# A change to a kernel

A Trainium2 kernel in Tile. Each change is traced through the code before it is run; then its result is given, and at the end why.

## The inputs

From the reference program:

~~~python
D_MODEL = 1024
BATCH = 1
SEQ = 2048
DEPTH = 2
N_A_LAYERS = DEPTH // 2
N_B_LAYERS = DEPTH - N_A_LAYERS
SSM_EXPAND = 2
D_INNER = SSM_EXPAND * D_MODEL
SSM_HEAD_DIM = 64
SSM_HEADS = D_INNER // SSM_HEAD_DIM
SSM_GROUPS = 4
SSM_STATE = 128
CONV_WIDTH = 4
CHUNK = 256
CONV_DIM = D_INNER + 2 * SSM_GROUPS * SSM_STATE
SSM_IN_DIM = D_INNER + CONV_DIM + SSM_HEADS
MLA_HEADS = 16
QK_NOPE = 64
QK_ROPE = 32
V_HEAD = 64
Q_LORA = 384
KV_LORA = 256
ROPE_BASE = 10000.0
Q_BLOCK = 128
MLA_IN_DIM = Q_LORA + MLA_HEADS * V_HEAD
EPS = 1e-6
kernel_name = "yoco_mamba2_mla_hybrid"
~~~

The reference program's inputs, by name, type and shape:

~~~text
x: float32 [1, 2048, 1024]
positions: int32 [1, 2048]
g_pre: float32 [2, 1024]
ssm_w_in: float32 [1, 1024, 5152]
ssm_conv_w: float32 [1, 4, 3072]
ssm_conv_b: float32 [1, 3072]
ssm_dt_bias: float32 [1, 32]
ssm_A_log: float32 [1, 32]
ssm_D: float32 [1, 32]
ssm_g_out: float32 [1, 2048]
ssm_w_out: float32 [1, 2048, 1024]
kv_g_in: float32 [1024]
kv_w_down: float32 [1024, 288]
kv_g_latent: float32 [256]
kv_w_up: float32 [256, 2048]
mla_w_in: float32 [1, 1024, 1408]
mla_g_q: float32 [1, 384]
mla_w_uq: float32 [1, 384, 1536]
mla_w_out: float32 [1, 1024, 1024]
g_final: float32 [1024]
~~~

## The kernel

This version passes the check below. Parts that the changes do not touch are left out, as marked.

~~~python
from contextlib import ExitStack
import numpy as np
import concourse.bass as bass
import concourse.tile as tile
from concourse import mybir
from concourse._compat import with_exitstack
F32 = mybir.dt.float32
F32R = mybir.dt.float32r
BF16 = mybir.dt.bfloat16
I32 = mybir.dt.int32
AF = mybir.ActivationFunctionType
ALU = mybir.AluOpType
AX = mybir.AxisListType
PSUM = bass.MemoryType.PSUM
DRAM = bass.MemoryType.DRAM
P = 128
T = 2048
D = 1024
DI = 2048
G = 4
H = 32
NH = 16
EPS = 1e-6
TB = 512
NB = T // TB
KD = D // P
NEG = -1.0e30
WRAW = 3
WSP = 7
NHT = 7
NP = 44
LAG = 20
DEPTH = 2
CREDIT = {1: ("TV",), 2: ("", "TVTV"), 3: ("", "TV", "TVTV"), 4: ("", "TV", "", "TVTVTV")}
MAGIC = 12582912.0
TWO_PI = 6.283185307179586
PI_LO = 3.1415925
INV = [
# ... lines 39 to 44 left out
class Net:
    def __init__(self, tc, a):
        self.tc, self.nc, self.a = tc, tc.nc, a
        self.n = 0
        self.lag = 4
    def name(self, s):
        self.n += 1
        return f"{s}_{self.n}"
    def t(self, pool, tag, shape, dt=F32, bufs=None):
        return pool.tile(shape, dt, name=self.name(tag), tag=tag, bufs=bufs)
    def mm3(self, out, l_hi, l_lo, r_hi, r_lo, start, stop):
        mm = self.nc.tensor.matmul
        mm(out, l_hi, r_hi, start=start, stop=False)
        mm(out, l_hi, r_lo, start=False, stop=False)
        mm(out, l_lo, r_hi, start=False, stop=stop)
    def split(self, hi, lo, src, scale=None):
        nc = self.nc
        if scale is None:
            nc.scalar.activation(hi, src, AF.Copy)
            nc.vector.tensor_tensor(lo, src, hi.bitcast(F32), ALU.subtract)
        else:
            nc.scalar.activation(hi, src, AF.Copy, scale=scale)
            nc.vector.scalar_tensor_tensor(lo, src, scale, hi.bitcast(F32), ALU.mult, ALU.subtract)
    def wunit(self, src, n, scale=None):
        raw = self.t(self.wp, "wraw", [P, TB], bufs=WRAW)
        self.nc.sync.dma_start(raw[:, :n], src)
        w = self.t(self.wp, "wsp", [P, 2, TB], F32R, bufs=WSP)
        self.split(w[:, 0, :n], w[:, 1, :n], raw[:, :n], scale)
        return w
    def rsqrt(self, pool, ms, n):
        v = self.nc.vector
        x = self.t(pool, "rsx", [P, 4])[:, :n]
        v.tensor_scalar(x, ms, EPS, None, ALU.add)
        b = self.t(pool, "rsb", [P, 4], I32)[:, :n]
        v.tensor_scalar(b, x.bitcast(I32), 1, None, ALU.logical_shift_right)
        y = self.t(pool, "rsy", [P, 4], bufs=6)[:, :n]
        v.tensor_scalar(y.bitcast(I32), b, -1, 0x5F3759DF, ALU.mult, ALU.add)
        for _ in range(3):
            s = self.t(pool, "rss", [P, 4])[:, :n]
            v.tensor_tensor(s, y, y, ALU.mult)
            q = self.t(pool, "rsq", [P, 4])[:, :n]
            v.scalar_tensor_tensor(q, x, -0.5, s, ALU.mult, ALU.mult)
            y2 = self.t(pool, "rsy", [P, 4], bufs=6)[:, :n]
            v.scalar_tensor_tensor(y2, q, 1.5, y, ALU.add, ALU.mult)
            y = y2
        return y
    def rows_rms(self, tiles, junk, width):
        nc = self.nc
        ms = self.t(self.sm, "ms", [P, 4])
        for i, (x, j) in enumerate(zip(tiles, junk)):
            nc.scalar.activation(j, x, AF.Square, scale=float(width) ** -0.5,
                                 accum_out=ms[:, i:i + 1])
        return self.rsqrt(self.sm, ms[:, :len(tiles)], len(tiles))
    def transposed(self, tiles, k, tag="tr"):
        ps = self.t(self.pp, tag, [P, TB])
        for i, x in enumerate(tiles):
            self.nc.tensor.transpose(ps[:, i * P:(i + 1) * P], x[:, k * P:(k + 1) * P], self.ident)
        return ps
    def constants(self, cp):
        nc, a = self.nc, self.a
        self.ident = cp.tile([P, P], F32, name="ident")
        self.triu = cp.tile([P, P], F32, name="triu")
        nc.sync.dma_start(self.ident, a["c_ident"])
        nc.sync.dma_start(self.triu, a["c_triu"])
    def mamba(self, ctx):
        tc, nc, a = self.tc, self.nc, self.a
        cp = ctx.enter_context(tc.tile_pool(name="fc", bufs=1))
        self.wp = ctx.enter_context(tc.tile_pool(name="wp", bufs=4))
        self.sp = ctx.enter_context(tc.tile_pool(name="sp", bufs=2))
        self.sm = ctx.enter_context(tc.tile_pool(name="sm", bufs=4))
        self.pp = ctx.enter_context(tc.tile_pool(name="pp", bufs=2, space=PSUM))
        self.fd = ctx.enter_context(tc.tile_pool(name="fd", bufs=2, space=DRAM))
        def const(name, shape, src):
            t = cp.tile(shape, F32, name=name)
            nc.sync.dma_start(t, src)
            return t
        self.ones = cp.tile([P, P], F32, name="ones")
        nc.vector.memset(self.ones, 1.0)
        self.g0 = const("g0", [P, KD], a["g_pre0"])
        self.go = const("go", [P, 16], a["ssm_g_out"])
        cw = const("cw", [P, 24 * 4], a["conv_w"])
        cb = const("cb", [P, 24], a["conv_b"])
        self.cw = cp.tile([P, 24 * 4], F32, name="cwh")
        self.cb = cp.tile([P, 24], F32, name="cbh")
        nc.vector.tensor_scalar(self.cw, cw, 0.5, None, ALU.mult)
        nc.vector.tensor_scalar(self.cb, cb, 0.5, None, ALU.mult)
        self.dtb = const("dtb", [P, H], a["ssm_dt_bias"].partition_broadcast(P))
        self.ea = const("ea", [P, H], a["ssm_A_log"].partition_broadcast(P))
        nc.scalar.activation(self.ea, self.ea, AF.Exp)
        self.Dsk = const("Dsk", [P, H], a["ssm_D"].partition_broadcast(P))
        self.halo = cp.tile([P, 24, 3], F32, name="halo")
        nc.vector.memset(self.halo, 0.0)
        wdt = self.t(self.wp, "wraw", [P, TB], bufs=WRAW)
        nc.sync.dma_start(wdt[:, :KD * H].rearrange("p (k c) -> p k c", k=KD),
                          a["ssm_w_in"][:, DI + 3072:].rearrange("(k p) c -> p k c", p=P))
        self.wdt = cp.tile([P, 2, KD * H], F32R, name="wdt")
        self.split(self.wdt[:, 0, :], self.wdt[:, 1, :], wdt[:, :KD * H])
        self.state = [None] * G
        self.xT, self.dtv, self.conv, self.sz, self.yT, self.rr, self.hs = {}, {}, {}, {}, {}, {}, {}
        items = [(b, g) for b in range(NB) for g in range(G)]
        for part in (self.prep(0), self.steps(0), self.xbc(0, 0), self.zgate(0, 0)):
            for _ in part:
                pass
        for n, (b, g) in enumerate(items):
            parts, total = [], 0
            if n:
                parts.append(self.outp(*items[n - 1]))
                total += 8
            if n + 1 < len(items):
                if g == G - 1:
                    parts += [self.prep(b + 1), self.steps(b + 1)]
                    total += 5
                parts += [self.xbc(*items[n + 1]), self.zgate(*items[n + 1])]
                total += 24
            scan, done, step = self.ssd(b, g), 0, 0
            for part in parts:
                for _ in part:
                    step += 1
                    while done * total < 12 * step and done < 12:
                        next(scan, None)
                        done += 1
            for _ in scan:
                pass
        for _ in self.outp(*items[-1]):
            pass
    def prep(self, b):
        nc = self.nc
        xT = [self.t(self.sp, "xT", [P, 2, TB], F32R, bufs=9) for _ in range(KD)]
        for half in range(2):
            t0 = b * TB + half * 256
            xs = [self.t(self.sp, "h", [P, D], bufs=NHT) for _ in range(2)]
            for i in range(2):
                nc.sync.dma_start(xs[i], self.a["x"][t0 + i * P:t0 + (i + 1) * P, :])
            r = self.rows_rms(xs, [self.t(self.sp, "big", [P, D], bufs=2) for _ in xs], D)
            for i in range(2):
                nc.vector.tensor_scalar(xs[i], xs[i], r[:, i:i + 1], None, ALU.mult)
            cols = slice(half * 256, half * 256 + 256)
            for k in range(KD):
                ps = self.transposed(xs, k)
                self.split(xT[k][:, 0, cols], xT[k][:, 1, cols], ps[:, :256], self.g0[:, k:k + 1])
                if k % 4 == 3:
                    yield
        self.xT[b] = xT
    def xbc(self, b, g):
        nc, w_in, xT = self.nc, self.a["ssm_w_in"], self.xT[b]
        outs = []
        for chans, tag, bufs in (([16 + g, 20 + g], "BC", 4), ([4 * g + j for j in range(4)], "xs", 8)):
            banks = [self.t(self.pp, "mm", [P, TB], bufs=4) for _ in chans]
            for k in range(KD):
                rows = slice(k * P, (k + 1) * P)
                if tag == "BC":
                    raw = self.t(self.wp, "wraw", [P, TB], bufs=WRAW)
                    both = w_in[rows, DI + DI:DI + DI + 1024].rearrange("p (n q c) -> p n q c", n=2, q=G)
                    nc.sync.dma_start(raw[:, :256].rearrange("p (n c) -> p n c", n=2),
                                      both[:, :, g, :])
                    w = self.t(self.wp, "wsp", [P, 2, TB], F32R, bufs=WSP)
                    self.split(w[:, 0, :256], w[:, 1, :256], raw[:, :256])
                else:
                    w = self.wunit(w_in[rows, DI + g * 512:DI + (g + 1) * 512], 512)
                for i in range(len(chans)):
                    s = slice(i * P, (i + 1) * P)
                    self.mm3(banks[i], w[:, 0, s], w[:, 1, s], xT[k][:, 0, :], xT[k][:, 1, :],
                             k == 0, k == KD - 1)
                yield
            for i, ch in enumerate(chans):
                raw = self.t(self.sp, "craw", [P, TB + 3], bufs=2)
                nc.gpsimd.tensor_copy(raw[:, 0:3], self.halo[:, ch, :])
                nc.scalar.activation(raw[:, 3:], banks[i], AF.Copy)
                nc.gpsimd.tensor_copy(self.halo[:, ch, :], raw[:, TB:TB + 3])
                acc = self.t(self.sp, "cacc", [P, TB], bufs=2)
                wk = [self.cw[:, 4 * ch + k:4 * ch + k + 1] for k in range(4)]
                nc.scalar.activation(acc, raw[:, 0:TB], AF.Identity, scale=wk[0], bias=self.cb[:, ch:ch + 1])
                for k in range(1, 4):
                    nc.vector.scalar_tensor_tensor(acc, raw[:, k:k + TB], wk[k], acc, ALU.mult, ALU.add)
                o = self.t(self.sp, tag, [P, TB], bufs=bufs)
                nc.scalar.activation(o, acc, AF.Tanh)
                nc.vector.scalar_tensor_tensor(o, o, 1.0, acc, ALU.add, ALU.mult)
                outs.append(o)
        self.conv[b, g] = outs
    def zgate(self, b, g):
        nc, xT = self.nc, self.xT[b]
        banks = [self.t(self.pp, "mm", [P, TB], bufs=4) for _ in range(4)]
        for k in range(KD):
            w = self.wunit(self.a["ssm_w_in"][k * P:(k + 1) * P, g * 512:(g + 1) * 512], 512)
            for i in range(4):
                s = slice(i * P, (i + 1) * P)
                self.mm3(banks[i], xT[k][:, 0, s], xT[k][:, 1, s], w[:, 0, :], w[:, 1, :],
                         k == 0, k == KD - 1)
            yield
        out = []
        for i in range(4):
            sz = self.t(self.sp, "sz", [P, TB], bufs=5)
            nc.scalar.activation(sz, banks[i], AF.Tanh, scale=0.5)
            nc.vector.scalar_tensor_tensor(sz, sz, 1.0, banks[i], ALU.add, ALU.mult)
            out.append(sz)
        self.sz[b, g] = out
    def outp(self, b, g):
        nc, a, t0 = self.nc, self.a, b * TB
        if g == 0:
            self.hs[b] = [self.t(self.sp, "h", [P, D], bufs=NHT) for _ in range(4)]
            for i in range(4):
                nc.sync.dma_start(self.hs[b][i], a["x"][t0 + i * P:t0 + (i + 1) * P, :])
        hs, yT, rr = self.hs[b], self.yT.pop((b, g)), self.rr.pop((b, g))
        for n in range(2):
            banks = [self.t(self.pp, "mm", [P, TB], bufs=4) for _ in range(4)]
            for j in range(4):
                r0 = g * 512 + j * P
                w = self.wunit(a["ssm_w_out"][r0:r0 + P, n * 512:(n + 1) * 512], 512,
                               self.go[:, 4 * g + j:4 * g + j + 1])
                for i in range(4):
                    self.mm3(banks[i], yT[i][:, 0, j, :], yT[i][:, 1, j, :], w[:, 0, :], w[:, 1, :],
                             j == 0, j == 3)
                if j < 3:
                    yield
            for i in range(4):
                hv = hs[i][:, n * 512:(n + 1) * 512]
                nc.vector.scalar_tensor_tensor(hv, banks[i], rr[:, i:i + 1], hv, ALU.mult, ALU.add)
            yield
        if g == G - 1:
            for i in range(4):
                nc.sync.dma_start(self.h_d[t0 + i * P:t0 + (i + 1) * P, :], hs[i])
                if "dbg_h" in a:
                    nc.sync.dma_start(a["dbg_h"][t0 + i * P:t0 + (i + 1) * P, :], hs[i])
    def steps(self, b):
        nc, v, xT = self.nc, self.nc.vector, self.xT[b]
        ps = self.t(self.pp, "tr", [P, TB])
        for k in range(KD):
            h = slice(k * H, (k + 1) * H)
            self.mm3(ps[0:H, :], self.wdt[:, 0, h], self.wdt[:, 1, h], xT[k][:, 0, :], xT[k][:, 1, :],
                     k == 0, k == KD - 1)
        wk = [self.t(self.sp, "big", [P, D], bufs=2) for _ in range(2)]
        rt = wk[1][0:H, 512:1024]
        nc.scalar.activation(rt, ps[0:H, :], AF.Copy)
        ps = self.t(self.pp, "tr", [P, TB])
        for c in range(4):
            nc.tensor.transpose(ps[:, c * H:(c + 1) * H], rt[:, c * P:(c + 1) * P], self.ident[0:H, 0:H])
        raw, e, q, p, dA, cT = (wk[0][:, n * P:n * P + P] for n in range(6))
        def tmp(tag):
            return self.t(self.sp, tag, [P, P])
        def b4(x):
            return x.unsqueeze(1).to_broadcast([P, 4, H])
        def v4(x):
            return x.rearrange("p (c h) -> p c h", c=4)
        v.tensor_tensor(v4(raw), v4(ps[:, :P]), b4(self.dtb), ALU.add)
        v.scalar_tensor_tensor(e, raw, -1.0, raw, ALU.mult, ALU.max)
        nc.scalar.activation(e, e, AF.Exp, scale=-1.0)
        v.tensor_scalar(q, e, 2.0, None, ALU.add)
        v.reciprocal(q, q)
        v.tensor_tensor(e, e, q, ALU.mult)
        v.tensor_tensor(q, e, e, ALU.mult)
        v.tensor_scalar(p, q, 2.0 / 17, 2.0 / 15, ALU.mult, ALU.add)
        for n in (13, 11, 9, 7, 5, 3, 1):
            v.tensor_tensor(p, p, q, ALU.mult)
            v.tensor_scalar(p, p, 2.0 / n, None, ALU.add)
        v.tensor_tensor(p, p, e, ALU.mult)
        dt = tmp("d_dt")
        v.scalar_tensor_tensor(dt, raw, 0.0, p, ALU.max, ALU.add)
        v.tensor_tensor(v4(dA), v4(dt), b4(self.ea), ALU.mult)
        ps = self.t(self.pp, "tr", [P, TB])
        nc.tensor.matmul(ps[:, 0:P], self.triu, dA, start=True, stop=True)
        nc.tensor.matmul(ps[:, P:2 * P], self.ones, dA, start=True, stop=True)
        nc.tensor.matmul(ps[:, 2 * P:3 * P], dA, self.triu, start=True, stop=True)
        cum, ecum, dec, wend = tmp("d_cum"), tmp("d_ecum"), tmp("d_dec"), tmp("d_wend")
        nc.scalar.activation(cum, ps[:, 0:P], AF.Copy)
        nc.scalar.activation(ecum, cum, AF.Exp, scale=-1.0)
        nc.scalar.activation(dec, ps[:, P:2 * P], AF.Exp, scale=-1.0)
        v.tensor_tensor(wend, ps[:, P:2 * P], cum, ALU.subtract)
        nc.scalar.activation(wend, wend, AF.Exp, scale=-1.0)
        v.tensor_tensor(wend, wend, dt, ALU.mult)
        v.tensor_copy(cT, ps[:, 2 * P:3 * P])
        d = self.fd.tile([P, P], F32, name=self.name("cumT"), tag="cumT")
        nc.sync.dma_start(d, cT)
        self.dtv[b] = dt, cum, ecum, dec, wend, d
        yield
    def ssd(self, b, g):
        nc, v, act = self.nc, self.nc.vector, self.nc.scalar.activation
        dt, cum, ecum, dec, wend, cumT = self.dtv[b]
        BT, CT, *xs = self.conv.pop((b, g))
        szs = self.sz.pop((b, g))
        ms = self.t(self.sm, "ms", [P, 4])
        self.yT[b, g] = []
        def v8(x):
            return x.rearrange("p (h d) -> p h d", h=8)
        for c in range(4):
            s = slice(c * P, (c + 1) * P)
            h0 = c * H + g * 8
            def heads(x):
                return x[:, h0:h0 + 8].unsqueeze(2).to_broadcast([P, 8, 64])
            first = b == 0 and c == 0
            last = b == NB - 1 and c == 3
            E = self.t(self.sp, "big", [P, D], bufs=2).rearrange("p (h t) -> p h t", h=8)
            nc.sync.dma_start(E.rearrange("p h t -> p (h t)"),
                              cumT[h0:h0 + 8, :].rearrange("h t -> (h t)").partition_broadcast(P))
            pb = self.t(self.pp, "tr", [P, TB])
            nc.tensor.transpose(pb[:, 0:P], BT[:, s], self.ident)
            nc.tensor.matmul(pb[:, P:2 * P], BT[:, s], CT[:, s], start=True, stop=True)
            Bt = self.t(self.sp, "Bt", [P, P], bufs=2)
            act(Bt, pb[:, 0:P], AF.Copy)
            CB = self.t(self.sp, "CB", [P, P], bufs=2)
            v.tensor_tensor(CB, pb[:, P:2 * P], self.triu, ALU.mult)
            for h in range(8):
                v.tensor_scalar(E[:, h, :], E[:, h, :], cum[:, h0 + h:h0 + h + 1], 0.0, ALU.subtract, ALU.max)
            act(E, E, AF.Exp, scale=-1.0)
            v.tensor_tensor(E, E, CB.unsqueeze(1).to_broadcast([P, 8, P]), ALU.mult)
            yield
            px = self.t(self.pp, "tr", [P, TB])
            for j in range(4):
                nc.tensor.transpose(px[:, j * P:(j + 1) * P], xs[j][:, s], self.ident)
            Xd = self.t(self.sp, "Xd", [P, TB], bufs=2)
            v.tensor_tensor(v8(Xd), v8(px), heads(dt), ALU.mult)
            Xw = self.t(self.sp, "Xw", [P, TB], bufs=2)
            y = self.t(self.sp, "y", [P, TB], bufs=3)
            for h in range(8):
                hc = slice(h * 64, (h + 1) * 64)
                act(Xw[:, hc], px[:, hc], AF.Copy, scale=wend[:, h0 + h:h0 + h + 1])
                act(y[:, hc], px[:, hc], AF.Copy, scale=self.Dsk[:, g * 8 + h:g * 8 + h + 1])
            yi = self.t(self.pp, "yy", [P, TB])
            for h in range(8):
                hc = slice(h * 64, (h + 1) * 64)
                nc.tensor.matmul(yi[:, hc], E[:, h, :], Xd[:, hc], start=True, stop=True)
            v.tensor_tensor(y, y, yi, ALU.add)
            if not first:
                pi = self.t(self.pp, "yy", [P, TB])
                nc.tensor.matmul(pi, CT[:, s], self.state[g], start=True, stop=True)
                t = self.t(self.sp, "yt", [P, TB], bufs=2)
                v.tensor_tensor(v8(t), v8(pi), heads(ecum), ALU.mult)
                v.tensor_tensor(y, y, t, ALU.add)
            if not last:
                pst = self.t(self.pp, "yy", [P, TB])
                nc.tensor.matmul(pst, Bt, Xw, start=True, stop=True)
                if first:
                    st = self.state[g] = self.t(self.sp, f"st{g}", [P, TB], bufs=1)
                    v.tensor_copy(st, pst)
                else:
                    st = self.state[g]
                    v.tensor_tensor(v8(st), v8(st), heads(dec), ALU.mult)
                    v.tensor_tensor(st, st, pst, ALU.add)
            yield
            v.tensor_tensor(y, y, szs[c], ALU.mult)
            junk = self.t(self.sp, "yt", [P, TB], bufs=2)
            act(junk, y, AF.Square, scale=0.5 * 512.0 ** -0.5, accum_out=ms[:, c:c + 1])
            ps = self.t(self.pp, "tr", [P, TB])
            for j in range(4):
                nc.tensor.transpose(ps[:, j * P:(j + 1) * P], y[:, j * P:(j + 1) * P], self.ident)
            u = self.t(self.sp, "yT", [P, 2, 4, P], F32R, bufs=5)
            self.split(u[:, 0], u[:, 1], ps.rearrange("p (j t) -> p j t", j=4))
            self.yT[b, g].append(u)
            yield
        r = self.rsqrt(self.sm, ms, 4)
        rr = self.t(self.sm, "rr", [P, 4])
        v.tensor_scalar(rr, r, 0.5, None, ALU.mult)
        self.rr[b, g] = rr
    def mla(self, ctx):
        tc, nc, a = self.tc, self.nc, self.a
        cp = ctx.enter_context(tc.tile_pool(name="mc", bufs=1))
        self.wp = ctx.enter_context(tc.tile_pool(name="mw", bufs=4))
        self.sp = ctx.enter_context(tc.tile_pool(name="msp", bufs=2))
        self.sm = ctx.enter_context(tc.tile_pool(name="msm", bufs=4))
        self.pp = ctx.enter_context(tc.tile_pool(name="mpp", bufs=2, space=PSUM))
        def const(name, shape, src):
            t = cp.tile(shape, F32, name=name)
            nc.sync.dma_start(t, src)
            return t
        self.g1 = const("g1", [P, KD], a["g_pre1"])
        self.gk = const("gk", [P, KD], a["kv_g_in"])
        self.gkl = const("gkl", [P, 2], a["kv_g_latent"])
        self.gqs = const("gq", [P, 3], a["mla_g_q"])
        nc.vector.tensor_scalar(self.gqs, self.gqs, 96.0 ** -0.5, None, ALU.mult)
        self.inv = const("invf", [P, 1], a["c_inv"])
        self.halfpi = cp.tile([P, 1], F32, name="halfpi")
# ... lines 415 to 419 left out
        hs = []
# ... lines 421 to 435 left out
    def rope_tables(self, b):
# ... lines 437 to 440 left out
        v.tensor_copy(ang, pi)
        v.tensor_scalar(ang, ang, self.inv[:, 0:1], None, ALU.mult)
        k = self.t(self.sp, "rk", [P, TB], bufs=2)
        v.tensor_scalar(k, ang, 1.0 / TWO_PI, MAGIC, ALU.mult, ALU.add)
        v.tensor_scalar(k, k, MAGIC, None, ALU.subtract)
        for c in (C1, C2, C3):
            v.scalar_tensor_tensor(ang, k, -c, ang, ALU.mult, ALU.add)
        v.tensor_scalar(ang, ang, PI_LO, -PI_LO, ALU.min, ALU.max)
        cos = self.t(self.sp, "cs", [P, TB], bufs=3)
        v.scalar_tensor_tensor(cos, ang, -1.0, ang, ALU.mult, ALU.max)
        nc.scalar.activation(cos, cos, AF.Sin, scale=-1.0, bias=self.halfpi)
        nc.scalar.activation(ang, ang, AF.Sin)
        return cos, ang
    def rope(self, p1, p2, cos, sin, d1, d2, n, t0):
        nc, v = self.nc, self.nc.vector
        for pa, fa, pb, fb, op, d in ((p1, cos, p2, sin, ALU.subtract, d1), (p1, sin, p2, cos, ALU.add, d2)):
            x = self.t(self.sp, "rx", [P, TB], bufs=3)
            y = self.t(self.sp, "ry", [P, TB], bufs=2)
            v.tensor_tensor(x[:n], pa[:n], fa[:n], ALU.mult)
            v.tensor_tensor(y[:n], pb[:n], fb[:n], ALU.mult)
            v.tensor_tensor(x[:n], x[:n], y[:n], op)
            u = self.t(self.sp, "ev", [P, 2, TB], F32R, bufs=5)
            self.split(u[:n, 0, :], u[:n, 1, :], x[:n])
            nc.sync.dma_start(d[:, :, t0:t0 + TB], u[:n].bitcast(F32))
    def token_gemm(self, hT, w, n, width):
        banks = [self.t(self.pp, "mm", [P, TB], bufs=4) for _ in range(4)]
        for k in range(n):
            u = w(k)
            for i in range(4):
                s = slice(i * P, (i + 1) * P)
                self.mm3(banks[i][:, :width], hT[k][0][:, s], hT[k][1][:, s],
                         u[:, 0, :width], u[:, 1, :width], k == 0, k == n - 1)
        return banks
    def chan_gemm(self, xT, w, n):
        banks = [self.t(self.pp, "mm", [P, TB], bufs=4) for _ in range(4)]
        for k in range(n):
            u = w(k)
            for i in range(4):
                s = slice(i * P, (i + 1) * P)
                self.mm3(banks[i], u[:, 0, s], u[:, 1, s], xT[k][0], xT[k][1],
                         k == 0, k == n - 1)
        return banks
    def latent(self, banks, width, total, gain, tags):
        nc = self.nc
        raw = [self.t(self.sp, "lraw", [P, D], bufs=4) for _ in range(4)]
        for i in range(4):
            nc.scalar.activation(raw[i][:, :total], banks[i][:, :total], AF.Copy)
        r = self.rows_rms([x[:, :width] for x in raw], [x[:, 512:512 + width] for x in raw], width)
        nrm = [x[:, 512:512 + width] for x in raw]
        for i in range(4):
            nc.vector.tensor_scalar(nrm[i], raw[i][:, :width], r[:, i:i + 1], None, ALU.mult)
        out = []
        for k in range(width // P):
            ps = self.transposed(nrm, k)
            u = [self.t(self.sp, t, [P, TB], F32R, bufs=n) for t, n in tags]
            self.split(u[0], u[1], ps, gain[:, k:k + 1])
            out.append(u)
        return out, raw
    def mla_in(self, b):
        nc, a, v = self.nc, self.a, self.nc.vector
        t0 = b * TB
        hT = self.normed(b)
        cos, sin = self.rope_tables(b)
        banks = self.token_gemm(
            hT, lambda k: self.wunit(a["kv_w_down"][k * P:(k + 1) * P, :], 288, self.gk[:, k:k + 1]), KD, 288)
        cT, raw = self.latent(banks, 256, 288, self.gkl, (("clat", 4), ("clat", 4)))
        pk = []
        for j in range(2):
            ps = self.t(self.pp, "tr", [P, TB])
            for i in range(4):
                nc.tensor.transpose(ps[0:16, i * P:(i + 1) * P], raw[i][:, 256 + 16 * j:272 + 16 * j], self.ident)
            pk.append(ps)
        self.rope(pk[0], pk[1], cos, sin, self.kr_d[0:16], self.kr_d[16:32], 16, t0)
        w_in = a["mla_w_in"]
        banks = self.token_gemm(
            hT, lambda k: self.wunit(w_in[k * P:(k + 1) * P, 0:384], 384, self.g1[:, k:k + 1]), KD, 384)
        qT, _ = self.latent(banks, 384, 384, self.gqs, (("qlat", 6), ("qlat", 6)))
        for n in range(2):
            c0 = 384 + n * 512
            banks = self.chan_gemm(
                hT, lambda k: self.wunit(w_in[k * P:(k + 1) * P, c0:c0 + 512], 512, self.g1[:, k:k + 1]), KD)
            for i in range(4):
                sz = self.t(self.sp, "sz", [P, TB], bufs=5)
                nc.scalar.activation(sz, banks[i], AF.Tanh, scale=0.5)
                v.scalar_tensor_tensor(sz, sz, 1.0, banks[i], ALU.add, ALU.mult)
                r0 = n * 512 + i * P
                nc.sync.dma_start(self.gate_d[r0:r0 + P, t0:t0 + TB], sz)
        for n in range(2):
            banks = self.chan_gemm(
                cT, lambda k: self.wunit(a["kv_w_up"][k * P:(k + 1) * P, n * 512:(n + 1) * 512], 512), 2)
            for i in range(4):
                u = self.t(self.sp, "ev", [P, 2, TB], F32R, bufs=5)
                self.split(u[:, 0, :], u[:, 1, :], banks[i])
                r0 = n * 512 + i * P
                nc.sync.dma_start(self.kn_d[r0:r0 + P, :, t0:t0 + TB], u.bitcast(F32))
        for n in range(2):
            banks = self.token_gemm(
# ... lines 538 to 557 left out
    def attention(self, ctx):
        tc, nc, a, v = self.tc, self.nc, self.a, self.nc.vector
        cp = ctx.enter_context(tc.tile_pool(name="ac", bufs=1))
        hp = ctx.enter_context(tc.tile_pool(name="hp", bufs=2))
        sp = ctx.enter_context(tc.tile_pool(name="asp", bufs=2))
        pp = ctx.enter_context(tc.tile_pool(name="app", bufs=1, space=PSUM))
        idb = cp.tile([P, P], BF16, name="idb")
        v.tensor_copy(idb, self.ident)
        mk = cp.tile([P, 256], BF16, name="mk")
        mf = cp.tile([P, P], F32, name="mf")
# ... lines 568 to 570 left out
        def load(h, n):
            ts = slice(n * TB, (n + 1) * TB)
            Q = self.t(hp, "Q", [96, 2, TB], F32R, bufs=4)
            K = self.t(hp, "K", [96, 2, TB], F32R, bufs=8)
            V = self.t(hp, "V", [P, 4, P], F32R, bufs=8)
            nc.gpsimd.dma_start(K[0:64], self.kn_d[h * 64:(h + 1) * 64, :, ts])
            nc.gpsimd.dma_start(K[64:96], self.kr_d[:, :, ts])
            nc.gpsimd.dma_start(Q[0:64], self.qn_d[h * 64:(h + 1) * 64, :, ts])
            nc.gpsimd.dma_start(Q[64:80], self.q1_d[h * 16:(h + 1) * 16, :, ts])
            nc.gpsimd.dma_start(Q[80:96], self.q2_d[h * 16:(h + 1) * 16, :, ts])
            nc.gpsimd.dma_start(V, self.v_d[ts, h * P:(h + 1) * P].rearrange("(k p) d -> p k d", p=P))
            return Q, K, V
        def scores(h, qb, st):
            tiles[h, qb] = load(h, qb)
            Q = tiles[h, qb][0]
            late = []
            for j in range(4):
# ... lines 588 to 592 left out
                for n in range(nb):
# ... lines 594 to 597 left out
                    K = tiles[h, n][1]
# ... lines 599 to 614 left out
                def exp(n, j=j, nb=nb, banks=banks, nm=nm, p=p, sm=sm):
                    s, w = banks[n]
                    if True:
                        x = self.t(sp, "Pr", [P, TB], bufs=NP)
                        nc.scalar.activation(x[:, :w], s[:, :w], AF.Exp, bias=nm, accum_out=sm[:, n:n + 1])
                        p.append(x)
                    if n == nb - 1:
                        v.tensor_reduce(sums[h][:, 4 * qb + j:4 * qb + j + 1], sm[:, :nb], AX.X, ALU.add)
# ... lines 623 to 625 left out
        def turn(h, qb, kb, st):
            jj = kb - 4 * qb
            j0 = 0 if jj <= 0 else min(jj, 2)
            pt = self.t(pp, "PT", [P, TB], bufs=3)
            for j in range(j0, 4):
                nc.tensor.transpose(pt[:, j * P:(j + 1) * P],
                                    st["P"][j][kb // 4][:, kb % 4 * P:kb % 4 * P + P], self.ident)
            u = self.t(sp, "PTs", [P, 2, TB], F32R, bufs=5)
            c = slice(j0 * P, TB)
            self.split(u[:, 0, c], u[:, 1, c], pt[:, c])
            return u, c
        def values(h, qb, kb, st, u, c):
            V = tiles[h, kb // 4][2]
            if kb == 0:
                st["O"] = self.t(pp, "O", [P, TB], bufs=1)
            nk = 4 * qb + 4
            nc.tensor.matmul(st["O"][:, c], V[:, kb % 4, :], u[:, 0, c], start=kb == 0, stop=False)
            nc.tensor.matmul(st["O"][:, c], V[:, kb % 4, :], u[:, 1, c], start=False, stop=kb == nk - 1)
            if kb == nk - 1:
                finish(h, qb, st)
# ... lines 646 to 661 left out
        tiles = {}
        states = [{"P": []} for _ in jobs]
        sums = {}
        def ahead():
            for n, (h, qb) in enumerate(jobs):
                if qb == 0:
                    sums[h] = self.t(sp, "sum", [P, 16], bufs=3)
                yield from scores(h, qb, states[n])
        units = [(h, qb, kb, states[n]) for n, (h, qb) in enumerate(jobs) for kb in range(4 * qb + 4)]
        held = []
        def work(what):
            if what == "T" and units:
                a = units.pop(0)
                held.append((a, turn(*a)))
            elif what == "V" and held and (len(held) > DEPTH or not units):
                a, (u, c) = held.pop(0)
                values(*a, u, c)
# ... lines 679 to 687 left out
    def back(self, ctx):
        tc, nc, a, v = self.tc, self.nc, self.a, self.nc.vector
        cp = ctx.enter_context(tc.tile_pool(name="bc", bufs=1))
        self.wp = ctx.enter_context(tc.tile_pool(name="bw", bufs=2))
        self.sp = ctx.enter_context(tc.tile_pool(name="bsp", bufs=2))
        self.sm = ctx.enter_context(tc.tile_pool(name="bsm", bufs=4))
        self.pp = ctx.enter_context(tc.tile_pool(name="bpp", bufs=2, space=PSUM))
        gf = cp.tile([P, D], F32, name="gf")
        nc.sync.dma_start(gf, a["g_final"].partition_broadcast(P))
        w = []
        for k in range(KD):
            row = []
            for n in range(2):
                raw = self.t(self.wp, "wraw", [P, TB])
                nc.sync.dma_start(raw, a["mla_w_out"][k * P:(k + 1) * P, n * 512:(n + 1) * 512])
                u = cp.tile([P, 2, TB], F32R, name=f"wo{k}_{n}")
# ... lines 704 to 706 left out
        for b in range(NB):
# ... lines 708 to 732 left out
            for n in range(2):
                banks = [self.t(self.pp, "mm", [P, TB], bufs=6) for _ in range(4)]
                for k in range(KD):
                    for i in range(4):
                        s = slice(i * P, (i + 1) * P)
                        self.mm3(banks[i], oT[k][:, 0, s], oT[k][:, 1, s], w[k][n][:, 0, :], w[k][n][:, 1, :],
                                 k == 0, k == KD - 1)
                for i in range(4):
                    hv = hs[i][:, n * 512:(n + 1) * 512]
                    v.tensor_tensor(hv, hv, banks[i], ALU.add)
            junk = [self.t(self.sp, "junk", [P, D]) for _ in range(4)]
            r = self.rows_rms(hs, junk, D)
            for i in range(4):
                r0 = b * TB + i * P
                v.scalar_tensor_tensor(hs[i], hs[i], r[:, i:i + 1], gf, ALU.mult, ALU.mult)
                nc.sync.dma_start(a["out"][r0:r0 + P, :], hs[i])
    def run(self):
        tc = self.tc
        with ExitStack() as whole:
            cp = whole.enter_context(tc.tile_pool(name="const", bufs=1))
            dp = whole.enter_context(tc.tile_pool(name="dram", bufs=1, space=DRAM))
            self.constants(cp)
            self.h_d = dp.tile([T, D], F32, name="h_d")
            self.gate_d = dp.tile([D, T], F32, name="gate_d")
            self.o_d = dp.tile([2, D, T], F32, name="o_d")
            self.ri_d = dp.tile([NH, T], F32, name="ri_d")
            self.qn_d = dp.tile([1024, 2, T], F32, name="qn_d")
            self.q1_d = dp.tile([256, 2, T], F32, name="q1_d")
            self.q2_d = dp.tile([256, 2, T], F32, name="q2_d")
            self.kn_d = dp.tile([1024, 2, T], F32, name="kn_d")
            self.kr_d = dp.tile([32, 2, T], F32, name="kr_d")
            self.v_d = dp.tile([T, 2048], F32, name="v_d")
            for part in (self.mamba, self.mla, self.attention, self.back):
                with ExitStack() as ctx:
                    if part == self.attention:
                        ctx.enter_context(tc.manual_schedule(engines={mybir.EngineType.PE}))
                    part(ctx)
def layout(x, positions, g_pre, ssm_w_in, ssm_conv_w, ssm_conv_b, ssm_dt_bias, ssm_A_log, ssm_D,
           ssm_g_out, ssm_w_out, kv_g_in, kv_w_down, kv_g_latent, kv_w_up, mla_w_in, mla_g_q,
           mla_w_uq, mla_w_out, g_final):
    def cols(v):
        return np.asarray(v).reshape(-1, P).T
    i = np.arange(P)
    up = np.asarray(kv_w_up).reshape(256, NH, 2, 64)
    uq = np.asarray(mla_w_uq)[0].reshape(384, NH, 96)
    out = {
        "x": np.asarray(x)[0], "positions": np.asarray(positions)[0],
        "g_pre0": cols(g_pre[0]), "g_pre1": cols(g_pre[1]), "ssm_w_in": np.asarray(ssm_w_in)[0],
        "conv_w": np.asarray(ssm_conv_w)[0].reshape(4, 24, P).transpose(2, 1, 0).reshape(P, 96),
        "conv_b": cols(ssm_conv_b[0]), "ssm_dt_bias": np.asarray(ssm_dt_bias)[0],
        "ssm_A_log": np.asarray(ssm_A_log)[0], "ssm_D": np.asarray(ssm_D)[0],
        "ssm_g_out": cols(ssm_g_out[0]), "ssm_w_out": np.asarray(ssm_w_out)[0],
        "kv_g_in": cols(kv_g_in), "kv_w_down": np.asarray(kv_w_down), "kv_g_latent": cols(kv_g_latent),
        "kv_w_up": np.concatenate([up[:, :, 0].reshape(256, 1024), up[:, :, 1].reshape(256, 1024)], axis=1),
        "mla_w_in": np.asarray(mla_w_in)[0], "mla_g_q": cols(mla_g_q[0]),
        "mla_w_uq": np.concatenate([uq[:, :, 0:64].reshape(384, 1024), uq[:, :, 64:80].reshape(384, 256),
                                    uq[:, :, 80:96].reshape(384, 256)], axis=1),
        "mla_w_out": np.asarray(mla_w_out)[0], "g_final": np.asarray(g_final),
        "c_ident": np.eye(P, dtype=np.float32),
        "c_triu": (i[:, None] <= i[None, :]).astype(np.float32),
        "c_mask": np.where(i[:, None] >= i[None, :], 0.0, NEG).astype(np.float32),
        "c_inv": np.tile(np.array(INV, np.float32), P // 16)[:, None],
    }
    return {k: np.ascontiguousarray(v) for k, v in out.items()}
def kernel(**inputs):
    import concourse.bacc as bacc
    from concourse.bass_utils import run_bass_kernel_spmd
    arrays = layout(**inputs)
    nc = bacc.Bacc("TRN2", target_bir_lowering=False, num_devices=1)
    aps = {}
    for k, v in arrays.items():
        aps[k] = nc.dram_tensor(f"in_{k}_dram", v.shape, mybir.dt.from_np(v.dtype), kind="ExternalInput").ap()
    aps["out"] = nc.dram_tensor("out_0_dram", (T, D), F32, kind="ExternalOutput").ap()
    with tile.TileContext(nc, schedule_with_timeline_sim=True) as tc:
        Net(tc, aps).run()
    r = run_bass_kernel_spmd(nc, [{f"in_{k}_dram": v for k, v in arrays.items()}], core_ids=[0])
    return r.results[0]["out_0_dram"].reshape(1, T, D)
~~~

## The check

Each version is built for the chip and then run in the instruction-level simulator with its race detector on. The run must end, and the outputs must be finite and agree with the reference within bounds. A version can fail by a data race, a semaphore race, a deadlock, NaN or inf, wrong values, a read of memory that it has not written, or a refusal by the build. The simulator fills memory that was never written with NaN and refuses most reads of bytes that still belong to an earlier tile. Tile gives a tile its slot at its first write; tiles of one tag take their slots in the order in which the code first writes them, while other ready work may be reordered; a deadlock over slots is found when the kernel is built.

## Change 1, to the kernel above

~~~diff
--- before.py
+++ after.py
@@ -26,8 +26,9 @@
 KD = D // P
 NEG = -1.0e30
 WRAW = 3
-WSP = 7
-NHT = 7
+MANUAL = lambda n: (n.attention,)
+WSP = 5
+NHT = 8
 NP = 44
 LAG = 20
 DEPTH = 2
@@ -96,7 +97,7 @@
                                  accum_out=ms[:, i:i + 1])
         return self.rsqrt(self.sm, ms[:, :len(tiles)], len(tiles))
     def transposed(self, tiles, k, tag="tr"):
-        ps = self.t(self.pp, tag, [P, TB])
+        ps = self.t(self.pp, tag, [P, TB], bufs=3)
         for i, x in enumerate(tiles):
             self.nc.tensor.transpose(ps[:, i * P:(i + 1) * P], x[:, k * P:(k + 1) * P], self.ident)
         return ps
@@ -140,8 +141,9 @@
         self.wdt = cp.tile([P, 2, KD * H], F32R, name="wdt")
         self.split(self.wdt[:, 0, :], self.wdt[:, 1, :], wdt[:, :KD * H])
         self.state = [None] * G
-        self.xT, self.dtv, self.conv, self.sz, self.yT, self.rr, self.hs = {}, {}, {}, {}, {}, {}, {}
+        self.xn, self.xT, self.dtv, self.conv, self.sz, self.yT, self.rr, self.hs = {}, {}, {}, {}, {}, {}, {}, {}
         items = [(b, g) for b in range(NB) for g in range(G)]
+        self.load_x(0)
         for part in (self.prep(0), self.steps(0), self.xbc(0, 0), self.zgate(0, 0)):
             for _ in part:
                 pass
@@ -151,11 +153,13 @@
                 parts.append(self.outp(*items[n - 1]))
                 total += 8
             if n + 1 < len(items):
-                if g == G - 1:
-                    parts += [self.prep(b + 1), self.steps(b + 1)]
-                    total += 5
                 parts += [self.xbc(*items[n + 1]), self.zgate(*items[n + 1])]
                 total += 24
+            if g == G - 2 and b + 1 < NB:
+                self.load_x(b + 1)
+                parts += [self.prep(b + 1), self.steps(b + 1)]
+                total += 3
+            total = max(total, 24)
             scan, done, step = self.ssd(b, g), 0, 0
             for part in parts:
                 for _ in part:
@@ -167,29 +171,30 @@
                 pass
         for _ in self.outp(*items[-1]):
             pass
+    def load_x(self, b):
+        nc = self.nc
+        self.xn[b] = xs = [self.t(self.sp, "h", [P, D], bufs=NHT) for _ in range(4)]
+        for i in range(4):
+            r0 = b * TB + i * P
+            nc.sync.dma_start(xs[i], self.a["x"][r0:r0 + P, :])
+        r = self.rows_rms(xs, [self.t(self.sp, "yt", [P, D], BF16, bufs=2) for _ in xs], D)
+        for i in range(4):
+            nc.vector.tensor_scalar(xs[i], xs[i], r[:, i:i + 1], None, ALU.mult)
     def prep(self, b):
-        nc = self.nc
-        xT = [self.t(self.sp, "xT", [P, 2, TB], F32R, bufs=9) for _ in range(KD)]
-        for half in range(2):
-            t0 = b * TB + half * 256
-            xs = [self.t(self.sp, "h", [P, D], bufs=NHT) for _ in range(2)]
-            for i in range(2):
-                nc.sync.dma_start(xs[i], self.a["x"][t0 + i * P:t0 + (i + 1) * P, :])
-            r = self.rows_rms(xs, [self.t(self.sp, "big", [P, D], bufs=2) for _ in xs], D)
-            for i in range(2):
-                nc.vector.tensor_scalar(xs[i], xs[i], r[:, i:i + 1], None, ALU.mult)
-            cols = slice(half * 256, half * 256 + 256)
-            for k in range(KD):
-                ps = self.transposed(xs, k)
-                self.split(xT[k][:, 0, cols], xT[k][:, 1, cols], ps[:, :256], self.g0[:, k:k + 1])
-                if k % 4 == 3:
-                    yield
-        self.xT[b] = xT
+        xs = self.xn.pop(b)
+        self.xT[b] = []
+        for k in range(KD):
+            ps = self.transposed(xs, k)
+            u = self.t(self.sp, "xT", [P, 2, TB], F32R, bufs=8)
+            self.split(u[:, 0, :], u[:, 1, :], ps, self.g0[:, k:k + 1])
+            self.xT[b].append(u)
+            if k % 4 == 3:
+                yield
     def xbc(self, b, g):
         nc, w_in, xT = self.nc, self.a["ssm_w_in"], self.xT[b]
         outs = []
         for chans, tag, bufs in (([16 + g, 20 + g], "BC", 4), ([4 * g + j for j in range(4)], "xs", 8)):
-            banks = [self.t(self.pp, "mm", [P, TB], bufs=4) for _ in chans]
+            banks = [self.t(self.pp, "mm", [P, TB], bufs=3) for _ in chans]
             for k in range(KD):
                 rows = slice(k * P, (k + 1) * P)
                 if tag == "BC":
@@ -223,7 +228,7 @@
         self.conv[b, g] = outs
     def zgate(self, b, g):
         nc, xT = self.nc, self.xT[b]
-        banks = [self.t(self.pp, "mm", [P, TB], bufs=4) for _ in range(4)]
+        banks = [self.t(self.pp, "mm", [P, TB], bufs=3) for _ in range(4)]
         for k in range(KD):
             w = self.wunit(self.a["ssm_w_in"][k * P:(k + 1) * P, g * 512:(g + 1) * 512], 512)
             for i in range(4):
@@ -246,7 +251,7 @@
                 nc.sync.dma_start(self.hs[b][i], a["x"][t0 + i * P:t0 + (i + 1) * P, :])
         hs, yT, rr = self.hs[b], self.yT.pop((b, g)), self.rr.pop((b, g))
         for n in range(2):
-            banks = [self.t(self.pp, "mm", [P, TB], bufs=4) for _ in range(4)]
+            banks = [self.t(self.pp, "mm", [P, TB], bufs=3) for _ in range(4)]
             for j in range(4):
                 r0 = g * 512 + j * P
                 w = self.wunit(a["ssm_w_out"][r0:r0 + P, n * 512:(n + 1) * 512], 512,
@@ -267,18 +272,18 @@
                     nc.sync.dma_start(a["dbg_h"][t0 + i * P:t0 + (i + 1) * P, :], hs[i])
     def steps(self, b):
         nc, v, xT = self.nc, self.nc.vector, self.xT[b]
-        ps = self.t(self.pp, "tr", [P, TB])
+        ps = self.t(self.pp, "tr", [P, TB], bufs=3)
         for k in range(KD):
             h = slice(k * H, (k + 1) * H)
             self.mm3(ps[0:H, :], self.wdt[:, 0, h], self.wdt[:, 1, h], xT[k][:, 0, :], xT[k][:, 1, :],
                      k == 0, k == KD - 1)
-        wk = [self.t(self.sp, "big", [P, D], bufs=2) for _ in range(2)]
-        rt = wk[1][0:H, 512:1024]
+        wk = self.t(self.sp, "big", [P, D], bufs=2)
+        rt = self.t(self.sp, "yt", [H, TB], bufs=2)
         nc.scalar.activation(rt, ps[0:H, :], AF.Copy)
-        ps = self.t(self.pp, "tr", [P, TB])
+        ps = self.t(self.pp, "tr", [P, TB], bufs=3)
         for c in range(4):
             nc.tensor.transpose(ps[:, c * H:(c + 1) * H], rt[:, c * P:(c + 1) * P], self.ident[0:H, 0:H])
-        raw, e, q, p, dA, cT = (wk[0][:, n * P:n * P + P] for n in range(6))
+        raw, e, q, p, dA, cT = (wk[:, n * P:n * P + P] for n in range(6))
         def tmp(tag):
             return self.t(self.sp, tag, [P, P])
         def b4(x):
@@ -300,7 +305,7 @@
         dt = tmp("d_dt")
         v.scalar_tensor_tensor(dt, raw, 0.0, p, ALU.max, ALU.add)
         v.tensor_tensor(v4(dA), v4(dt), b4(self.ea), ALU.mult)
-        ps = self.t(self.pp, "tr", [P, TB])
+        ps = self.t(self.pp, "tr", [P, TB], bufs=3)
         nc.tensor.matmul(ps[:, 0:P], self.triu, dA, start=True, stop=True)
         nc.tensor.matmul(ps[:, P:2 * P], self.ones, dA, start=True, stop=True)
         nc.tensor.matmul(ps[:, 2 * P:3 * P], dA, self.triu, start=True, stop=True)
@@ -335,7 +340,7 @@
             E = self.t(self.sp, "big", [P, D], bufs=2).rearrange("p (h t) -> p h t", h=8)
             nc.sync.dma_start(E.rearrange("p h t -> p (h t)"),
                               cumT[h0:h0 + 8, :].rearrange("h t -> (h t)").partition_broadcast(P))
-            pb = self.t(self.pp, "tr", [P, TB])
+            pb = self.t(self.pp, "tr", [P, TB], bufs=3)
             nc.tensor.transpose(pb[:, 0:P], BT[:, s], self.ident)
             nc.tensor.matmul(pb[:, P:2 * P], BT[:, s], CT[:, s], start=True, stop=True)
             Bt = self.t(self.sp, "Bt", [P, P], bufs=2)
@@ -347,7 +352,7 @@
             act(E, E, AF.Exp, scale=-1.0)
             v.tensor_tensor(E, E, CB.unsqueeze(1).to_broadcast([P, 8, P]), ALU.mult)
             yield
-            px = self.t(self.pp, "tr", [P, TB])
+            px = self.t(self.pp, "tr", [P, TB], bufs=3)
             for j in range(4):
                 nc.tensor.transpose(px[:, j * P:(j + 1) * P], xs[j][:, s], self.ident)
             Xd = self.t(self.sp, "Xd", [P, TB], bufs=2)
@@ -383,7 +388,7 @@
             v.tensor_tensor(y, y, szs[c], ALU.mult)
             junk = self.t(self.sp, "yt", [P, TB], bufs=2)
             act(junk, y, AF.Square, scale=0.5 * 512.0 ** -0.5, accum_out=ms[:, c:c + 1])
-            ps = self.t(self.pp, "tr", [P, TB])
+            ps = self.t(self.pp, "tr", [P, TB], bufs=3)
             for j in range(4):
                 nc.tensor.transpose(ps[:, j * P:(j + 1) * P], y[:, j * P:(j + 1) * P], self.ident)
             u = self.t(self.sp, "yT", [P, 2, 4, P], F32R, bufs=5)
@@ -463,7 +468,7 @@
             self.split(u[:n, 0, :], u[:n, 1, :], x[:n])
             nc.sync.dma_start(d[:, :, t0:t0 + TB], u[:n].bitcast(F32))
     def token_gemm(self, hT, w, n, width):
-        banks = [self.t(self.pp, "mm", [P, TB], bufs=4) for _ in range(4)]
+        banks = [self.t(self.pp, "mm", [P, TB], bufs=3) for _ in range(4)]
         for k in range(n):
             u = w(k)
             for i in range(4):
@@ -472,7 +477,7 @@
                          u[:, 0, :width], u[:, 1, :width], k == 0, k == n - 1)
         return banks
     def chan_gemm(self, xT, w, n):
-        banks = [self.t(self.pp, "mm", [P, TB], bufs=4) for _ in range(4)]
+        banks = [self.t(self.pp, "mm", [P, TB], bufs=3) for _ in range(4)]
         for k in range(n):
             u = w(k)
             for i in range(4):
@@ -506,7 +511,7 @@
         cT, raw = self.latent(banks, 256, 288, self.gkl, (("clat", 4), ("clat", 4)))
         pk = []
         for j in range(2):
-            ps = self.t(self.pp, "tr", [P, TB])
+            ps = self.t(self.pp, "tr", [P, TB], bufs=3)
             for i in range(4):
                 nc.tensor.transpose(ps[0:16, i * P:(i + 1) * P], raw[i][:, 256 + 16 * j:272 + 16 * j], self.ident)
             pk.append(ps)
@@ -762,9 +767,9 @@
             self.kn_d = dp.tile([1024, 2, T], F32, name="kn_d")
             self.kr_d = dp.tile([32, 2, T], F32, name="kr_d")
             self.v_d = dp.tile([T, 2048], F32, name="v_d")
-            for part in (self.mamba, self.mla, self.attention, self.back):
+            for part in getattr(self, 'parts', None) or (self.mamba, self.mla, self.attention, self.back):
                 with ExitStack() as ctx:
-                    if part == self.attention:
+                    if part in MANUAL(self):
                         ctx.enter_context(tc.manual_schedule(engines={mybir.EngineType.PE}))
                     part(ctx)
 def layout(x, positions, g_pre, ssm_w_in, ssm_conv_w, ssm_conv_b, ssm_dt_bias, ssm_A_log, ssm_D,
~~~

### Trace

1. The diff, hunk by hunk.
- Constants: `WSP` 7 to 5 (tag "wsp"), `NHT` 7 to 8 (tag "h"), new lambda `MANUAL`.
- `transposed`: tag "tr" gets `bufs=3`; the pool default was 2.
- `mamba`: new dict `self.xn`, `self.load_x(0)` ahead of the first parts; `prep` and `steps` of block b+1 move from g = 3 to g = 2; the totals change.
- `load_x`: four "h" tiles, a DMA from `x`, `rows_rms` with BF16 "yt" junk, scaling in place.
- `prep`: reads `xn`, makes one "xT" tile per k, `bufs=8`, over four token tiles.
- `xbc`, `zgate`, `outp`, `token_gemm`, `chan_gemm`: tag "mm" goes from 4 to 3 buffers.
- `steps`: one "big" tile instead of two, and `rt` becomes a "yt" tile of [32, 512].
- `steps`, `ssd`, `mla_in`: the remaining "tr" tiles get `bufs=3`.
- `run`: the part list comes through `getattr`, and the manual schedule is chosen by `MANUAL(self)`.

2. Space. PSUM in `mamba`: "tr" 3, "mm" 3, "yy" 2 make 8 banks, and the Trainium skill's PSUM page gives 8 banks of 2 KiB per partition. It fits exactly. In SBUF, "h" gains 4 KiB, "xT" loses 4 KiB, "wsp" loses 2 × 4 KiB. The BF16 "yt" junk is 1024 × 2 = 2048 bytes, equal to the old 512 × 4. The net change is a shrink of 8 KiB. In `back`, "mm" takes 6 banks; whether it also uses "tr" lies in left-out lines and stays undecided.

3. `load_x` and "h". Are eight slots enough? `load_x(0)` takes four. `outp(0,0)` takes four more at n = 1 for `hs[0]`. `load_x(1)` runs at n = 2 and is the third set; it takes the slots of the first, whose last readers are the transposes of `prep(0)`. `hs[1]` is made during item n = 5, after the stores of `hs[0]` in `outp(0,3)` during item n = 4. The order of first writes is consistent. The junk is a ScalarE output in SBUF with dtype BF16, and only `accum_out` in F32 is used. Legal.

4. `prep(b+1)` and "xT" with 8 slots. At g = 2 the parts are `outp`, `xbc(b,3)`, `zgate(b,3)`, then `prep(b+1)`. The last readers of block b's xT are in `zgate(b,3)`, written before the new xT tiles. Is `self.xT[b]` filled before `steps` reads it? The generator reads it on its first `next`, after `prep` is exhausted. `xbc(b+1,0)` comes at g = 3. Closed.

5. `steps` early. `dtv[b]` is still read by `ssd(b,2)` and `ssd(b,3)` while `dtv[b+1]` is made. Tags "d_dt" and the others use the pool default 2, and "cumT" has 2 in `fd`. The write for b+2 comes after `ssd(b,3)` in the code. The "yt" `rt` is written by ScalarE, then read by the four transposes. `wk` is one tile with six slices of 128 columns, 768 of 1024. Closed.

6. "mm" with 3 slots. `xbc` makes two banks for "BC", then four for "xs": `banks = [... bufs=3) for _ in chans]` with four chans. Does a fourth live bank have a slot? The loop is k outer, i inner, so all four banks accumulate from k = 0 to k = 7, and each is read first by `nc.scalar.activation(raw[:, 3:], banks[i], AF.Copy)`, after `k == KD - 1`.

7. Slots by hand for `xbc(0,0)`. Call the BC banks B0, B1 and the xs banks X0 to X3. B0 and B1 take slots 0 and 1, X0 takes slot 2. X1 and X2 get slots 0 and 1 once the ScalarE copies have read B0 and B1. X3's first write is the matmul at k = 0, i = 3. All three slots are then held by X0, X1 and X2, so X3 waits for one of these to be released, X0 at the earliest after its matmuls of k = 7 and its copy.

8. Can reordering save it? Outside attention PE is not scheduled manually, so the matmuls of X0, X1, X2 for k = 1, 2, ... may be placed ahead of X3's matmul at k = 0. This would need the weights of all eight k to be available while X3 has done none of its work. The weights come from `wunit`, tag "wsp", now 5 slots. The weight of k = 0 is read by X3's matmul at k = 0 (`w[:, 0, s]`, `w[:, 1, s]` with i = 3), so its slot is not released before that matmul.

9. Count. W0 to W4 occupy the five "wsp" slots, each still owed to X3. W5 needs W0's slot. W0 waits for X3 at k = 0; X3 waits for a bank, X0 at the earliest; X0 waits for its matmul at k = 7, hence for W7, hence for W5. The cycle is W5 → W0 → X3 → X0 → W7 → W5. First writes of a tag keep code order, so W7 cannot overtake W5. Even if "wsp" had stayed at 7, W7 would need W0's slot.

10. Would `outp` differ? It has only j = 0 to 3, so four weights fit in five slots, and X3's counterpart could follow the other three banks if the scheduler reorders. That place is not decisive. `zgate` has four banks and KD = 8 and repeats the cycle of step 9. `token_gemm` with n = 8 has the same four banks; its "wsp" count is also 5.

11. `run`: `part in MANUAL(self)` compares bound methods, which are equal for the same object and function, so attention stays manual. `getattr` falls back to the full list. No fault.

12. Weighing. Steps 3 to 5 close with code order. The sums in step 2 show no refusal for `mamba`. Step 9 is a circular wait that no schedule avoids, met in the "xs" pass of the very first `xbc(0, 0)`, while the kernel is built. The forecast is a deadlock over slots.

Verdict before the run: it deadlocks (chance of passing: 2 in 100).

### Result

The version deadlocked.

~~~text
DeadlockException: Deadlock detected!
Tile h_1044_5428 (needed by I-5432, InstDMACopy from kernel.py::251) is waiting for a slot of tag 'h' of pool 'sp' (bufs=8); all of that tag's slots are held by h_283_1530, h_284_1531, h_285_1532, h_286_1533, h_464_2462, h_465_2463, h_466_2464, h_467_2465.
Tile mm_77_421 (needed by I-436, InstMatmult from kernel.py::58) is waiting for a slot of tag 'mm' of pool 'pp' (bufs=3); all of that tag's slots are held by mm_74_418, mm_75_419, mm_76_420.
Tile wsp_89_509 (needed by I-510, InstActivation from kernel.py::64) is waiting for a slot of tag 'wsp' of pool 'wp' (bufs=5); all of that tag's slots are held by wsp_79_424, wsp_81_441, wsp_83_458, wsp_85_475, wsp_87_492.
Tile craw_100_582 (needed by I-583, InstTensorCopy from kernel.py::216) is waiting for a slot of tag 'craw' of pool 'sp' (bufs=2); all of that tag's slots are held by craw_94_558, craw_97_570.
Tile wraw_110_610 (needed by I-611, InstDMACopy from kernel.py::71) is waiting for a slot of tag 'wraw' of pool 'wp' (bufs=3); all of that tag's slots are held by wraw_88_507, wraw_90_524, wraw_92_541.
Tile big_198_1105 (needed by I-1106, InstDMACopy from kernel.py::341) is waiting for a slot of tag 'big' of pool 'sp' (bufs=2); all of that tag's slots are held by big_135_772, big_161_907.
If the tiles on a line above must be live at the same time, raise bufs= for their tag or give some of them another tag.
  line 811, in kernel: with tile.TileContext(nc, schedule_with_timeline_sim=True) as tc:
~~~

## Trying a fix

Step 9 names this cycle. X3 is mm_77; X0 to X2 are mm_74 to mm_76; W0 to W4 are wsp_79 to wsp_87; W5 is wsp_89. All four-bank passes need "mm" 4. "yy", whose tiles are used in turn, gives up a bank, keeping "tr" 3.

~~~diff
--- before.py
+++ after.py
@@ -195,5 +195,5 @@
         outs = []
         for chans, tag, bufs in (([16 + g, 20 + g], "BC", 4), ([4 * g + j for j in range(4)], "xs", 8)):
-            banks = [self.t(self.pp, "mm", [P, TB], bufs=3) for _ in chans]
+            banks = [self.t(self.pp, "mm", [P, TB], bufs=4) for _ in chans]
             for k in range(KD):
                 rows = slice(k * P, (k + 1) * P)
@@ -229,5 +229,5 @@
     def zgate(self, b, g):
         nc, xT = self.nc, self.xT[b]
-        banks = [self.t(self.pp, "mm", [P, TB], bufs=3) for _ in range(4)]
+        banks = [self.t(self.pp, "mm", [P, TB], bufs=4) for _ in range(4)]
         for k in range(KD):
             w = self.wunit(self.a["ssm_w_in"][k * P:(k + 1) * P, g * 512:(g + 1) * 512], 512)
@@ -252,5 +252,5 @@
         hs, yT, rr = self.hs[b], self.yT.pop((b, g)), self.rr.pop((b, g))
         for n in range(2):
-            banks = [self.t(self.pp, "mm", [P, TB], bufs=3) for _ in range(4)]
+            banks = [self.t(self.pp, "mm", [P, TB], bufs=4) for _ in range(4)]
             for j in range(4):
                 r0 = g * 512 + j * P
@@ -364,5 +364,5 @@
                 act(Xw[:, hc], px[:, hc], AF.Copy, scale=wend[:, h0 + h:h0 + h + 1])
                 act(y[:, hc], px[:, hc], AF.Copy, scale=self.Dsk[:, g * 8 + h:g * 8 + h + 1])
-            yi = self.t(self.pp, "yy", [P, TB])
+            yi = self.t(self.pp, "yy", [P, TB], bufs=1)
             for h in range(8):
                 hc = slice(h * 64, (h + 1) * 64)
@@ -370,5 +370,5 @@
             v.tensor_tensor(y, y, yi, ALU.add)
             if not first:
-                pi = self.t(self.pp, "yy", [P, TB])
+                pi = self.t(self.pp, "yy", [P, TB], bufs=1)
                 nc.tensor.matmul(pi, CT[:, s], self.state[g], start=True, stop=True)
                 t = self.t(self.sp, "yt", [P, TB], bufs=2)
@@ -376,5 +376,5 @@
                 v.tensor_tensor(y, y, t, ALU.add)
             if not last:
-                pst = self.t(self.pp, "yy", [P, TB])
+                pst = self.t(self.pp, "yy", [P, TB], bufs=1)
                 nc.tensor.matmul(pst, Bt, Xw, start=True, stop=True)
                 if first:
@@ -469,5 +469,5 @@
             nc.sync.dma_start(d[:, :, t0:t0 + TB], u[:n].bitcast(F32))
     def token_gemm(self, hT, w, n, width):
-        banks = [self.t(self.pp, "mm", [P, TB], bufs=3) for _ in range(4)]
+        banks = [self.t(self.pp, "mm", [P, TB], bufs=4) for _ in range(4)]
         for k in range(n):
             u = w(k)
@@ -478,5 +478,5 @@
         return banks
     def chan_gemm(self, xT, w, n):
-        banks = [self.t(self.pp, "mm", [P, TB], bufs=3) for _ in range(4)]
+        banks = [self.t(self.pp, "mm", [P, TB], bufs=4) for _ in range(4)]
         for k in range(n):
             u = w(k)
~~~

With four "mm" slots X3 starts at k = 0, so W0 is released. In `mamba` the banks are 3 + 4 + 1 = 8. `yi`, `pi` and `pst` are each read by VectorE before the next is written, so one slot closes no cycle. Printed tags of `mla` take 3 + 4 = 7 banks. The risk is a further PSUM tag in left-out lines of `mla`, or "tr" beside six "mm" banks in `back`. The order of "h", "sz" and "yT" still fits its slots. Chance of passing: 80 in 100.

The patched version passed the check.

The run confirms that four "mm" slots break the cycle with `WSP = 5` and "tr" 3 kept, and that the banks fit; it was not run on a chip. The patch cures the fault and gives up the overlap of `yi`, `pi` and `pst`. "All four-bank passes need "mm" 4" is false: `outp` needs four weights, so by step 10 it could do with three slots, and the `cT` pass of `chan_gemm` has n = 2.

## Why change 1 failed

The rule that decides the case is that a tag gives out only its `bufs` slots and frees one after the last use of its tile, here a read. It is in the message and the code. It bites where k is the outer loop, because each bank is read out only after `k == KD - 1`, while each weight must be read by all four banks.

More weight slots would have to hold all eight weights: `WSP = 7` cannot cure it, since k = 7 needs an eighth. The original kernel had four "mm" slots, which protected the same loop.

On a chip. The build stops while the instructions are being ordered, so no program exists and nothing reaches a chip.

On a chip. The build stops while the instructions are being ordered, so no program exists and nothing reaches a chip.

The trace in hindsight. The forecast was right, and step 9 decided it. Step 2 left "tr" in `back` undecided. The patched version built with "tr" 3 in `transposed`, so the banks of `back` fit; its left-out lines cannot call `transposed` with that pool, since six "mm" banks and three more would be nine. Steps 3 to 5 are borne out: the patched version keeps those lines and passes, so the h and big lines of the message were downstream. The repeats that step 10 expects in `zgate` and `token_gemm` were not run; the patched version gives both four banks.

To carry over. When a change lowers `bufs` of an accumulator tag, count the banks that one k-outer loop keeps open until its last k, and check whether the weights that the missing bank still has to read are more than their own tag has slots.
